# A change to a kernel

A Trainium2 kernel in Tile. Each change is traced through the code before it is run; then its result is given, and at the end why.

## The inputs

From the reference program:

~~~python
D_MODEL = 1024
BATCH = 1
SEQ = 2048
DEPTH = 1
N_HEADS = 8
HEAD_DIM = 64
N_KV_HEADS = 2
GQA_GROUP = N_HEADS // N_KV_HEADS
ATTN_WIDTH = N_HEADS * HEAD_DIM
WINDOW = 128
BLOCK = 128
CONV_WIDTH = D_MODEL - ATTN_WIDTH
CONV_GROUPS = 8
CONV_K = 3
MIX_WIDTH = ATTN_WIDTH + CONV_WIDTH
KV_WIDTH = N_KV_HEADS * HEAD_DIM
IN_COLS = ATTN_WIDTH + 2 * KV_WIDTH + 3 * CONV_WIDTH
D_FF = 4 * D_MODEL
EPS = 1e-6
NEG_INF = -1e30
kernel_name = "hymba_swa_sink_shortconv_relu2"
_drawn_inputs = setup_inputs
def setup_inputs(seed: int = 0) -> dict:
    key = jax.random.key(seed)
    ks = jax.random.split(key, 14)
    f32 = jnp.float32
    def nrm(k, shape, scale):
        return jax.random.normal(k, shape, f32) * scale
    return {
        "x": nrm(ks[0], (BATCH, SEQ, D_MODEL), 1.0),
        "attn_norm_g": 1.0 + nrm(ks[1], (DEPTH, D_MODEL), 0.02),
        "w_in": nrm(ks[2], (DEPTH, D_MODEL, IN_COLS), D_MODEL ** -0.5),
        "q_norm_g": 1.0 + nrm(ks[3], (DEPTH, HEAD_DIM), 0.02),
        "k_norm_g": 1.0 + nrm(ks[4], (DEPTH, HEAD_DIM), 0.02),
        "sinks": nrm(ks[5], (DEPTH, N_HEADS), 0.5),
        "conv_w": nrm(ks[6], (DEPTH, CONV_K, CONV_WIDTH), CONV_K ** -0.5),
        "attn_out_g": 1.0 + nrm(ks[7], (DEPTH, ATTN_WIDTH), 0.02),
        "conv_out_g": 1.0 + nrm(ks[8], (DEPTH, CONV_WIDTH), 0.02),
        "w_out": nrm(ks[9], (DEPTH, MIX_WIDTH, D_MODEL), MIX_WIDTH ** -0.5),
        "mlp_norm_g": 1.0 + nrm(ks[10], (DEPTH, D_MODEL), 0.02),
        "w_up": nrm(ks[11], (DEPTH, D_MODEL, D_FF), D_MODEL ** -0.5),
        "w_down": nrm(ks[12], (DEPTH, D_FF, D_MODEL), D_FF ** -0.5),
    }
def setup_inputs(seed=0):
    import zlib
    import numpy as np
    out = dict(_drawn_inputs(seed))
    spreads = {}
    factors = {'q_norm_g': 4.636,
     'k_norm_g': 5.784,
     'sinks': 64.0,
     'attn_out_g': 75.3,
     'conv_out_g': 77.999,
     'mlp_norm_g': 14.421}
    for name, (base, spread) in spreads.items():
        noise = np.random.default_rng([zlib.crc32(name.encode()), seed]).standard_normal(out[name].shape)
        drawn = base * np.exp(spread * noise) if base else spread * noise
        out[name] = __import__('jax').numpy.asarray(drawn.astype(out[name].dtype))
    for name, factor in factors.items():
        out[name] = (out[name] * factor).astype(out[name].dtype)
    return out
~~~

## The kernel

This version passes the check below. Parts that the changes do not touch are left out, as marked.

~~~python
from contextlib import ExitStack, nullcontext
import concourse.bass as bass
import concourse.tile as tile
from concourse import mybir
from concourse._compat import with_exitstack
F32 = mybir.dt.float32
F32R = mybir.dt.float32r
BF16 = mybir.dt.bfloat16
I32 = mybir.dt.int32
U16 = mybir.dt.uint16
AF = mybir.ActivationFunctionType
ALU = mybir.AluOpType
AX = mybir.AxisListType
ET = mybir.EngineType
P = 128
D = 1024
S = 2048
KD = D // P
HEADS, KVH, DH = 8, 2, 64
GQ = HEADS // KVH
AW = HEADS * DH
CW = D - AW
NCT = CW // P
DFF = 4 * D
# ... lines 25 to 31 left out
CH = 512
NT = CH // P
NCHUNK = S // CH
NAT, NWOP, NW = 5, 4, 4
ORDER = (1, 2, 6, 5, 3, 7, 4)
ORDER_DOWN = (5, 3, 1, 2, 6, 7, 4)
GOES_ON = (2, 3, 4)
AFTER = {1: 2, 5: 3, 7: 4}
BW = 512
NB = BW // P
BLK = NB * BW
NCG = DFF // (2 * P)
NTB = S // (2 * BW)
FIRST = (1, 6, 2)
START = 4
BUNDLE, PRE, PRE_X = 3, 8, 12
LEAD, LEAD_DOWN = 3, 2
NOP = 10
EARLY = 4
# ... lines 51 to 56 stand in the diff
X_EVERY = 2
# ... lines 58 to 82 stand in the diff
    tc: tile.TileContext,
    x: bass.AP,
    attn_norm_g: bass.AP,
    w_in: bass.AP,
    q_norm_g: bass.AP,
    k_norm_g: bass.AP,
    sinks: bass.AP,
    conv_w: bass.AP,
    attn_out_g: bass.AP,
    conv_out_g: bass.AP,
# ... lines 93 to 97 left out
):
    nc = tc.nc
    xf = x[0]
# ... lines 101 to 104 left out
    both_pool = ctx.enter_context(tc.tile_pool(name="both", bufs=1, reuse_waits="tile"))
    wop_ctx = ExitStack()
    wop_pool = wop_ctx.enter_context(tc.tile_pool(name="wops", bufs=1, reuse_waits="tile"))
    mixers_ctx = ExitStack()
# ... lines 109 to 112 left out
    x1_dram = dram.tile([S, D], F32, name="x1_dram")
# ... lines 114 to 116 left out
    fop_dram = [
        [[dram.tile([P, 2, BW], F32, name=f"fop{tb}_{i}_{g}") for g in range(NCG // 2)] for i in range(len(ORDER))]
        for tb in range(NTB)
    ]
    rs_dram = [dram.tile([CH], F32, name=f"rs_dram{c}") for c in range(NCHUNK)]
    wds_dram = [[dram.tile([P, 2, BW], F32, name=f"wds{g}_{i}") for i in range(2)] for g in range(NCG // 2)]
    def bank(tag, name):
        return psum.tile([P, 512], F32, tag=tag, name=name, bufs=BANKS[tag])
    def row(tag, name, bufs, dt=F32):
        return pool.tile([P, D], dt, tag=tag, name=name, bufs=bufs)
# ... lines 127 to 146 left out
    def rsqrt(dst, ms):
        nc.gpsimd.tensor_scalar(ms, ms, EPS, None, op0=ALU.add)
        nc.gpsimd.tensor_tensor(dst, ms, mhalf[:, : ms.shape[1]], op=ALU.pow)
    stage = [0]
    def ahead(i):
        offset = PRIO[stage[0]][i]
        return tc.high_priority(offset=offset) if offset else nullcontext()
    parts_dram = {}
    n_pieces = [2]
    def raw_part(name):
        return pool.tile([P, 2048], F32, tag="raw", name=name, bufs=2)
    def high_low(c, name):
# ... lines 159 to 162 left out
        if name[2:4] == "wo" and c + 1 == NCHUNK:
            in_raw = name[5] == "1"
        if c and in_raw:
            return [pool.tile([P, 2048], F32R, tag="raw", name=f"{name}_{i}", bufs=2) for i in range(2)]
# ... lines 167 to 173 left out
    def load_raw(src_list, name):
        raw = raw_part(f"raw_{name}")
        for dst, src in src_list(raw):
            nc.sync.dma_start(dst, src)
        return raw
    def weights(src_list, c, name, gains=(None,) * 4):
        if c:
            hl = high_low(c, f"w_{name}{c}")
            with tc.high_priority(offset=100) if name == "wo11" and c + 1 == NCHUNK else nullcontext():
# ... lines 183 to 185 left out
        raw = raws.pop(name, None) or load_raw(src_list, name)
        hl = high_low(c, f"w_{name}")
        with ahead(7):
            for i, g in enumerate(gains):
                r = slice(i * 512, (i + 1) * 512)
                if g is None:
                    nc.scalar.copy(hl[0][:, r], raw[:, r])
                    nc.vector.tensor_tensor(hl[1][:, r], raw[:, r], hl[0][:, r].bitcast(F32), op=ALU.subtract)
                else:
                    nc.scalar.activation(hl[0][:, r], raw[:, r], AF.Copy, scale=g)
                    nc.vector.scalar_tensor_tensor(
                        hl[1][:, r], raw[:, r], g, hl[0][:, r].bitcast(F32), op0=ALU.mult, op1=ALU.subtract
                    )
        keep(hl, name)
        return hl
    def cols256(w, c0, pieces=1):
        def src(raw):
            r3 = raw.rearrange("p (k c) -> p k c", k=KD)
            w3 = w[:, c0 : c0 + 256].rearrange("(k p) c -> p k c", p=P)
            n = KD // pieces
            return [(r3[:, i * n : (i + 1) * n], w3[:, i * n : (i + 1) * n]) for i in range(pieces)]
        return src
    last_sum = [None]
    def mm3(ps, st, mv, first, last):
        nc.tensor.matmul(ps, st(0), mv(0), start=first, stop=False)
        nc.tensor.matmul(ps, st(0), mv(1), start=False, stop=False)
        last_sum[0] = nc.tensor.matmul(ps, st(1), mv(0), start=False, stop=last).ins
    def norm_stats(xt, name, rs=None, junk=None):
        if junk is None:
            junk = pool.tile([P, CHP], F32, tag="s2", name=f"junk_{name}", bufs=4)
        junk = junk.bitcast(BF16)[:, :D]
        ss = small.tile([P, 1], F32, tag="ss", name=f"ss_{name}", bufs=2)
        nc.scalar.activation(junk, xt, AF.Square, scale=D**-0.5, accum_out=ss)
        if rs is None:
            rs = small.tile([P, 1], F32, tag="rs", name=f"rs_{name}", bufs=2)
        rsqrt(rs, ss)
        return rs
    def scaled(xt, rs, gb):
        nc.vector.scalar_tensor_tensor(xt, xt, rs, gb, op0=ALU.mult, op1=ALU.mult)
    def norm(xt, gb, name):
        scaled(xt, norm_stats(xt, name), gb)
    def raised(xt, dst, name, tag="tr"):
        for k in range(2):
            pt = bank(tag, f"pt_{name}_{k}")
            for j in range(NB):
                r = slice(j * P, (j + 1) * P)
                nc.tensor.transpose(pt[:, r], xt[:, k, r], ident)
            nc.scalar.copy(dst(k), pt)
            yield
    def load_turned(xb, src, r0, jj):
        for pg in range(4):
            rows = src[r0 : r0 + BW].rearrange("(q i) (k c) -> i k q c", i=TS, k=2)
# ... lines 238 to 241 left out
    def turned(xb, k, dst, g, rs_row):
        nc.vector.transpose(dst, xb[:, k * BW : (k + 1) * BW])
        d3, r3 = dst.rearrange("p (t q) -> p t q", t=NT), rs_row.rearrange("p (q t) -> p t q", t=NT)
        nc.vector.scalar_tensor_tensor(d3, d3, g, r3, op0=ALU.mult, op1=ALU.mult)
    def x_put(tb, t, i, b):
        dst = xop_dram[tb][ORDER.index(i)]
        if tb:
            nc.sync.dma_start(dst[:, t * BW : (t + 1) * BW], b)
        else:
            nc.sync.dma_start(
                dst.rearrange("p (h t c) -> p h t c", h=2, t=NB)[:, :, t], b.rearrange("p (h c) -> p h c", h=2)
# ... lines 253 to 257 left out
    def x_blocks():
        for t in range(NT):
            tags = (("xt", 2), ("xt", 2), ("gb", 1), *((("x1", NT),) * 4), ("xt", 2))[2 * t : 2 * t + 2]
            rows = [row(tag, f"xt_m{c}_{t}", bufs) for c, (tag, bufs) in enumerate(tags)]
            for c, xt in enumerate(rows):
                r = (c * NT + t) * P
                nc.sync.dma_start(xt, x1_dram[r : r + P, :])
            for _ in range(X_WAIT):
                yield
            for c, xt in enumerate(rows):
                r = c * NT + t
                with ahead(12):
                    nc.scalar.activation(xt, xt, AF.Copy, scale=rs_x1[:, r : r + 1])
                for k in range(2):
                    with ahead(12), tc.issue_after(last_sum[0]):
                        pt = bank("tr", f"pt_m{c}_{t}_{k}").rearrange("p (j q) -> p j q", j=NB)
                        b = xt[:, k * BW : (k + 1) * BW]
                        for j in range(NB):
                            nc.tensor.transpose(pt[:, j], b[:, j * P : (j + 1) * P], ident)
                        nc.vector.tensor_tensor(
# ... lines 278 to 280 left out
                            op=ALU.mult,
                        )
                    yield
            b11, b21, b12, b22 = (xt[:, k * BW : (k + 1) * BW] for xt in rows for k in range(2))
            for i, b in ((3, b22), (1, b11), (2, b21)):
                x_put(0, t, i, b)
            yield
            for i, dst, a, b in ((5, b11, b12, b11), (7, b12, b22, b12), (6, b22, b22, b11), (4, b21, b21, b22)):
                with ahead(13):
                    nc.vector.tensor_tensor(dst, a, b, op=ALU.subtract)
                    x_put(0, t, i, dst)
                yield
    def gain_row(g, name):
        gb = row("gb", name, 1)
        nc.sync.dma_start(gb, g[0].partition_broadcast(P))
        return gb
# ... lines 297 to 339 stand in the diff
    def pieces(blk):
        return blk.rearrange("p (k c) -> p k c", k=NB)
    def load_op(src, name, raw=None, early=False):
        place, tag, bufs = (both_pool, "w", NW) if early else (ops, "op", NOP)
        op = place.tile([P, 2, 2, BW], F32R, tag=tag, name=f"op_{name}", bufs=bufs)
        if raw is None:
            raw = op[:, 1].bitcast(F32)
            nc.sync.dma_start(flat(raw), flat(src))
        nc.scalar.copy(op[:, 0], raw)
        nc.vector.tensor_tensor(op[:, 1], raw, op[:, 0].bitcast(F32), op=ALU.subtract)
        return op
    def load_x(tb, p):
        src = xop_dram[tb][ORDER.index(p)].rearrange("p (h k c) -> p h k c", h=2, k=2)
        ops_ = [load_op(src[:, h], f"x{tb}_{p}_{h}", early=p in ORDER[:2]) for h in range(2)]
# ... lines 354 to 356 left out
    def load_up(b, n, i, k):
        c0 = (2 * n + i - 1) * P
        nc.sync.dma_start(pieces(b), wu[(k - 1) * BW : k * BW, c0 : c0 + P].rearrange("(k p) c -> p k c", p=P))
    def split_up(blk, name):
        op = wop_pool.tile([P, 2, NB, P], F32R, tag="wop", name=f"wop_{name}", bufs=NWOP)
        hi, lo = (op[:, i].rearrange("p k c -> p (k c)") for i in range(2))
        splits.append(nc.scalar.copy(hi, blk).ins)
        lows.append(nc.vector.tensor_tensor(lo, blk, hi.bitcast(F32), op=ALU.subtract).ins)
# ... lines 365 to 368 left out
    def begin_mlp():
        xops[0, 1] = load_x(0, 1)
        for i, (m, p) in enumerate(early_ups):
            b = pool.tile([P, CHP], F32, tag="s2", name=f"wu_first{i}", bufs=4)[:, :BW]
# ... lines 373 to 375 left out
    raw0 = [raw_part(f"raw_q{half}") for half in range(2)]
    hl0 = [wop_pool.tile([P, 2, AW], F32R, tag="wop", name=f"w_q0_{k}", bufs=NWOP) for k in range(NWOP)]
    hl0 += [row("x1", f"w_q0_{k}", NT, F32R).rearrange("p (i c) -> p i c", i=2) for k in range(NWOP, KD)]
    h = parts(pool, "h", "a0")
    rs0_both = small.tile([P, 2, NT], F32, name="rs0")
    rs0, rs0_2 = rs0_both[:, 0], rs0_both[:, 1]
    g_rows = pool.tile([P, CHP], F32, tag="s2", name="g_rows", bufs=4)[:KD, :P]
    g_in_all = const.tile([P, KD], F32, name="g_in")
    g_in = [g_in_all[:, k : k + 1] for k in range(KD)]
    KH = KD // 2
    by_k = lambda w: w.rearrange("p (k c) -> p k c", k=KH)
# ... lines 387 to 389 left out
    g_cols = const.tile([P, KD], F32, name="g_cols")
# ... lines 391 to 406 left out
    def keep_q(half):
        d = dram.tile([2, P, 2048], F32, name=f"q{half}")
        parts_dram[f"q{half}"] = [d[i] for i in range(2)]
        for k in range(KH):
            nc.sync.dma_start(
                d[:, :, k * AW : (k + 1) * AW].rearrange("i p c -> p i c"), hl0[half * KH + k].bitcast(F32)
            )
    def first_chunk(first):
        x0 = first.tile([P, NT, D], F32, name="x0")
        def load_x0(k, n):
            r = slice(k * P, (k + n) * P)
            nc.sync.dma_start(x0[:, :, r], xf[:CH, r].rearrange("(t p) c -> p t c", p=P))
        def load_w0(k, n):
            nc.sync.dma_start(
                by_k(raw0[k // KH])[:, k % KH : k % KH + n],
                wi[k * P : (k + n) * P, :AW].rearrange("(k p) c -> p k c", p=P),
            )
        def split0(k):
            raw = by_k(raw0[k // KH])[:, k % KH]
            nc.scalar.copy(hl0[k][:, 0], raw)
            nc.vector.tensor_tensor(hl0[k][:, 1], raw, hl0[k][:, 0].bitcast(F32), op=ALU.subtract)
# ... lines 428 to 431 left out
        def moved(k):
# ... lines 433 to 435 left out
            else:
                nc.vector.tensor_scalar(h[0][:, k], pt, g_in[k], None, op0=ALU.mult)
            nc.vector.scalar_tensor_tensor(
                h[1][:, k], pt, g_in[k], h[0][:, k].bitcast(F32), op0=ALU.mult, op1=ALU.subtract
            )
        def product0(k, order):
            for i, t in order:
                a, b = ((0, 0), (0, 1), (1, 0))[i]
                nc.tensor.matmul(
# ... lines 445 to 448 left out
                    stop=k + i == KD + 1,
# ... lines 450 to 457 left out
        for k in range(2, KD, 2):
# ... lines 459 to 466 left out
        pg = bank("tr", "pg")[:, :KD]
        nc.tensor.transpose(pg, g_rows, ident[:KD, :KD])
# ... lines 469 to 471 left out
        pzs = [bank(tag, f"pz0_0_{t}") for t, tag in enumerate(("mm", "mm", "mm", "tr"))]
        for k in range(KD):
# ... lines 474 to 476 left out
            else:
                nc.scalar.copy(hl0[0][:, 0], by_k(raw0[0])[:, 0])
                moved(0)
                nc.vector.tensor_tensor(hl0[0][:, 1], by_k(raw0[0])[:, 0], hl0[0][:, 0].bitcast(F32), op=ALU.subtract)
            if k == KH - 1:
                raw = load_raw(cols256(wi, AW), "qkv2")
            if k == KD - 1:
                raws["wc0"] = load_raw(cols256(wi, O_C), "wc0")
                load_gains(1)
            if k >= KH:
                norm_stats(x0[:, k - KH], f"a0_{k - KH}", rs0[:, k - KH : k - KH + 1])
            if k + 1 < KD:
# ... lines 489 to 494 left out
            if k + 2 < KD:
                turn(k + 2)
        rs0_in = nc.gpsimd.tensor_tensor(rs0_2, rs0, rs0, op=ALU.mult).ins
        hl = high_low(0, "w_qkv2")
        for i in range(4):
            r = slice(i * 512, (i + 1) * 512)
            nc.scalar.copy(hl[0][:, r], raw[:, r])
            nc.vector.tensor_tensor(hl[1][:, r], raw[:, r], hl[0][:, r].bitcast(F32), op=ALU.subtract)
        keep(hl, "qkv2")
        keep_q(0)
        w4 = [w.rearrange("p (k c) -> p k c", k=KD) for w in hl]
        for t in range(NT):
            nc.scalar.activation(z0[t][:, :AW], pzs[t], AF.Copy, scale=rs0[:, t : t + 1])
        for t in range(NT):
            ps = bank("at", f"pz0_1_{t}")[:, :256]
            hk = lambda s, k, t=t: h[s][:, k, t * P : (t + 1) * P]
            for k in range(KD):
                mm3(ps, lambda s, k=k: hk(s, k), lambda s, k=k: w4[s][:, k, :], k == 0, k == KD - 1)
            z_in.append(nc.scalar.activation(z0[t][:, AW:], ps, AF.Copy, scale=rs0[:, t : t + 1]).ins)
# ... lines 514 to 518 left out
    with tc.tile_pool(name="mix_small", bufs=1) as mix_small, tc.tile_pool(name="mix", bufs=1) as mix:
# ... lines 520 to 524 left out
        def project_qkv(c, h, z):
            z += [zrow(f"z{c}_{t}") for t in range(NT)]
            both = [[by_k(w) for w in weights(None, c, f"q{half}")] for half in range(2)]
            w4 = [w.rearrange("p (k c) -> p k c", k=KD) for w in weights(None, c, "qkv2")]
            for pc, t in ((0, 0), (0, 1), (1, 0), (0, 2), (0, 3), (1, 1), (1, 2), (1, 3)):
# ... lines 530 to 532 left out
                wk = (lambda s, k: w4[s][:, k, :]) if pc else (lambda s, k: both[k // (KD // 2)][s][:, k % (KD // 2), :])
                for k in range(KD):
                    mm3(ps, lambda s, k=k: hk(s, k), lambda s, k=k: wk(s, k), k == 0, k == KD - 1)
                    if (k % 2 or not pc) and k < KD - 1:
                        yield
                nc.scalar.copy(z[t][:, pc * AW : pc * AW + n], ps)
                if pc and not t:
                    qk_norm(c * NT, z[0])
                yield
        for i in range(2):
            nc.gpsimd.memset(row("xt", f"xt_first{i}", 2)[:, :1], 0.0)
        nh = HEADS + KVH
        mix_small.tile([P, 8], F32, name="mix_pad")
        def qk_norm(b, zt):
# ... lines 547 to 551 left out
            nc.vector.tensor_reduce(ssq, sq, axis=AX.X, op=ALU.add)
            rq = mix_small.tile([P, nh], F32, tag="rq", name=f"rq_{nm}", bufs=2)
            rsqrt(rq, ssq)
            nc.vector.tensor_tensor(zqk, zqk, rq[:, :, None].to_broadcast([P, nh, DH]), op=ALU.mult)
            for i, (h0, h1) in enumerate(((0, HEADS), (HEADS, nh))):
                nc.vector.tensor_tensor(
                    zqk[:, h0:h1], zqk[:, h0:h1], g_qk[:, i, None, :].to_broadcast([P, h1 - h0, DH]), op=ALU.mult
                )
        def qk_transpose(b, zt):
            nm = f"b{b}"
            own = b % 2
            lo, hi = slice(0, DH), slice(DH, P)
# ... lines 564 to 570 left out
            for i, (a, o) in enumerate(((lo, hi), (hi, lo))):
                nc.scalar.copy(qt[a, :, i, :], p3[a])
                nc.vector.tensor_tensor(qt[o, :, i, :], p3[a], qt[a, :, i, :].bitcast(F32), op=ALU.subtract)
                nc.scalar.copy(kw[a, i, i, own, :], pk[a])
                nc.scalar.copy(kw[o, 1 - i, i, own, :], pk[a])
# ... lines 576 to 580 left out
        def softmax(b, qt):
# ... lines 582 to 585 left out
            for pr in range(HEADS // 2):
# ... lines 587 to 597 left out
                s2 = sc[:, pr * 2 : pr * 2 + 2, :]
                nc.scalar.copy(s2, ps[:, :, own, :])
                for j in range(2):
                    other = ps[:, j, 1 - own, :] if b else neg.to_broadcast([P, P])
                    nc.vector.copy_predicated(s2[:, j, :], later, other)
# ... lines 603 to 611 left out
            nc.vector.tensor_tensor(es, sink, ngm, op=ALU.add)
            nc.scalar.activation(es, es, AF.Exp)
            nc.vector.tensor_tensor(den, den, es, op=ALU.add)
            nc.vector.reciprocal(den, den)
            nc.vector.tensor_tensor(sc, sc, den[:, :, None].to_broadcast([P, HEADS, P]), op=ALU.mult)
            return sc
        def values(b, zt, v_before, sc, n_fill, fill):
            nm = f"b{b}"
            own = b % 2
            def probabilities(kv):
# ... lines 622 to 629 left out
                nc.scalar.copy(p0[:, 0, :], pt)
# ... lines 631 to 645 left out
            def split_values(v, dst, kv):
                vh = dst[:, :, kv, :]
                nc.scalar.copy(vh, v[:, None, :].to_broadcast([P, 2, DH]))
                nc.vector.tensor_tensor(dst[:, 0, 1 - kv, :], v, vh[:, 0, :].bitcast(F32), op=ALU.subtract)
            with ahead(4):
                if b:
                    nc.gpsimd.tensor_tensor(v_diff, zt[:, O_V:O_B], v_before, op=ALU.subtract)
                for kv in range(KVH):
                    zv = zt[:, O_V + kv * DH : O_V + (kv + 1) * DH]
                    split_values(zv, vz[:, own, kv], kv)
                    if b:
                        with tc.issue_after(z_in[-1]) if b < NT else nullcontext():
# ... lines 658 to 663 left out
            for kv in range(KVH):
                with ahead(5):
                    ps = bank("at", f"po_{nm}_{kv}")
                    po.append(ps)
                    n_mm = 2 * len(pps[kv])
                    for i, (part, vs, pp) in enumerate([(pa, vs, p) for vs, p in pps[kv] for pa in range(2)]):
# ... lines 670 to 673 left out
            with ahead(6):
                o = pool.tile([P, CHP], F32, tag="s2", name=f"o_{nm}", bufs=4)[:, :CH]
                for kv in range(KVH):
                    a, z_ = (slice(kv * DH, (kv + 1) * DH), slice((1 - kv) * DH, (2 - kv) * DH))
                    nc.scalar.copy(o[a], po[kv][z_])
                    nc.vector.tensor_tensor(o[a], po[kv][a], o[a], op=ALU.add)
                at = pool.tile([P, 2, NCT, P], F32R, tag="at", name=f"at_{nm}", bufs=NAT)
                ah, al = (at[:, i].rearrange("p i q -> p (i q)") for i in range(2))
                nc.scalar.copy(ah, o)
                nc.vector.tensor_tensor(al, o, ah.bitcast(F32), op=ALU.subtract)
                nc.scalar.activation(o, o, AF.Square)
                nc.vector.tensor_tensor(o[:, : 2 * P], o[:, : 2 * P], o[:, 2 * P :], op=ALU.add)
                nc.vector.tensor_tensor(o[:, :P], o[:, :P], o[:, P : 2 * P], op=ALU.add)
            return at, o
        def attn_rstd(b, sqa, dst):
            pa = bank("tr", f"pa_b{b}")
            nc.tensor.matmul(pa[:, :1], sqa[:, :P], mean, start=True, stop=True)
            ms = small.tile([P, 1], F32, tag="ms", name=f"ms_b{b}", bufs=2)
            nc.vector.tensor_copy(ms, pa[:, :1])
            rsqrt(dst, ms)
        def conv_pair(c, h, j, yt, ssc):
            nm = f"c{c}_{j}"
            def group(hl, ps, i):
                w4 = [w.rearrange("p (k c) -> p k c", k=KD) for w in hl]
                for k in range(KD):
                    mm3(
                        ps,
                        lambda s, k=k: w4[s][:, k, i * P : (i + 1) * P],
                        lambda s, k=k: h[s][:, k, :],
                        k == 0,
                        k == KD - 1,
                    )
                    if k < KD - 1:
                        yield
            hl = weights(cols256(wi, O_C + j * 256), c, f"wc{j}")
            gc = []
            for i in range(2):
                ps = bank("mm", f"pc_{nm}_{i}")
                yield from group(hl, ps, i)
                g = pool.tile([P, CHP], F32, tag="s2", name=f"u_{nm}_{i}", bufs=4)
                if c:
                    nc.scalar.copy(g[:, 2 : CH + 2], ps)
                else:
                    nc.vector.tensor_tensor(g[:, 2 : CH + 2], ps, rs0_row, op=ALU.mult)
                gc.append(g)
                yield
            hl = weights(cols256(wi, O_X + j * 256), c, f"wx{j}")
            conv = []
            for i in range(2):
                ct = 2 * j + i
                ps = bank("mm", f"px_{nm}_{i}")
                yield from group(hl, ps, i)
                u = gc[i]
                with ahead(10):
                    nc.gpsimd.tensor_copy(u[:, :2], halo[:, ct, :])
                    nc.vector.tensor_tensor(u[:, 2 : CH + 2], ps, u[:, 2 : CH + 2], op=ALU.mult)
                    nc.gpsimd.tensor_copy(halo[:, ct, :], u[:, CH : CH + 2])
                    y = pool.tile([P, CHP], F32, tag="s2", name=f"y_{nm}_{i}", bufs=4)[:, :CH]
                    nc.vector.tensor_scalar(y, u[:, :CH], cw[:, ct, 0:1], None, op0=ALU.mult)
                    for tap in (1, 2):
                        nc.vector.scalar_tensor_tensor(
                            y, u[:, tap : tap + CH], cw[:, ct, tap : tap + 1], y, op0=ALU.mult, op1=ALU.add
                        )
                conv.append(y)
                yield
            hl = weights(cols256(wi, O_B + j * 256), c, f"wb{j}")
            if not c and not j:
                keep_q(1)
            for i in range(2):
                ct = 2 * j + i
                ps = bank("mm", f"pb_{nm}_{i}")
                yield from group(hl, ps, i)
                y = conv[i]
                with ahead(10):
                    nc.vector.tensor_tensor(y, ps, y, op=ALU.mult)
                    yh = wop_pool.tile([P, 2, CH], F32R, tag="wop", name=f"yt_{nm}_{i}", bufs=NWOP)
                    yt.append(yh)
                    nc.scalar.copy(yh[:, 0], y)
                    nc.vector.tensor_tensor(yh[:, 1], y, yh[:, 0].bitcast(F32), op=ALU.subtract)
                    if ct == 0:
                        nc.scalar.activation(ssc, y, AF.Square)
                    else:
                        nc.scalar.activation(y, y, AF.Square)
                        nc.vector.tensor_tensor(ssc, ssc, y, op=ALU.add)
                yield
        ahead_parts = {}
        def out_weights(c, half, dh):
            cs = slice(dh * 512, (dh + 1) * 512)
            def src(raw):
                r3 = raw.rearrange("p (i c) -> p i c", i=NCT)
                if half:
# ... lines 765 to 772 left out
            gains = [g_y[:, half, i : i + 1] for i in range(NCT)]
            return weights(src, c, f"wo{half}{dh}", gains=gains)
        def out_projection(c, half, ys, rs, x1):
            for dh in range(2):
                cs = slice(dh * 512, (dh + 1) * 512)
                hi_first = dh and not half and c + 1 == NCHUNK
                hl = ahead_parts.pop((half, dh), None) or out_weights(c, half, dh)
                if half and dh and c + 1 == NCHUNK:
# ... lines 781 to 783 left out
                if half and not dh:
                    order = sorted(order, key=lambda x: (x[0] == NT - 1, x[1] == NCT - 1))
                pss = {}
                for t, i in order:
                    if not i:
                        pss[t] = bank("mm", f"pout{c}_{half}_{dh}_{t}")
                    ps = pss[t]
                    def y(s, i=i, t=t):
                        return ys[i][:, s, t * P : (t + 1) * P] if half else ys[t][:, s, i, :]
                    if hi_first and t == 0:
                        sums = [(a, 0, k) for k in range(NCT) for a in range(2)] + [(0, 1, k) for k in range(NCT)]
                        for n in range(3 * i, 3 * i + 3):
                            a, s, k = sums[n]
                            nc.tensor.matmul(
                                ps, ys[t][:, a, k, :], w4[s][:, k, :], start=n == 0, stop=n + 1 == len(sums)
                            )
                    else:
                        mm3(ps, y, lambda s, i=i: w4[s][:, i, :], i == 0, i == NCT - 1)
                    if i < NCT - 1:
                        yield
                        continue
                    with ahead(11):
                        nc.vector.scalar_tensor_tensor(
                            x1[t][:, cs], ps, rs[:, t : t + 1], x1[t][:, cs], op0=ALU.mult, op1=ALU.add
                        )
                        if dh and not half:
                            r = (c * NT + t) * P
                            eng = nc.gpsimd if c + 1 == NCHUNK else nc.sync
                            eng.dma_start(x1_dram[r : r + P, :], x1[t])
                            if c + 1 < NCHUNK:
                                norm_stats(x1[t], f"m{c}_{t}", rs_x1[:, c * NT + t : c * NT + t + 1])
                                if t + 1 == NT and c == NCHUNK - 2:
                                    rs_out(c)
                    yield
        def besides(c, before, h, yt, rc, x1, h_next, z_next):
# ... lines 819 to 828 stand in the diff
            for t in range(NT):
                r = (c * NT + t) * P
                xr = row("x1", f"x1_{c}_{t}", NT)
# ... lines 832 to 844 stand in the diff
                    if (i, j) == PC:
                        pc = bank("tr", f"pc{c}")
                        for t in range(NT):
                            nc.tensor.matmul(
                                pc[:, t : t + 1], ssc[:, t * P : (t + 1) * P], mean, start=True, stop=True
                            )
                        ms = mix_small.tile([P, NT], F32, tag="msc", name=f"ms_c{c}", bufs=1)
                        with tc.high_priority(offset=SOON):
                            if c:
                                if c + 1 == NCHUNK:
                                    nc.scalar.copy(ms, pc[:, :NT])
                                else:
                                    nc.vector.tensor_copy(ms, pc[:, :NT])
                                rsqrt(rc, ms)
                            else:
                                nc.vector.tensor_tensor(ms, pc[:, :NT], rs0_2, op=ALU.mult)
                                rsqrt(rc, ms)
                                nc.gpsimd.tensor_tensor(rc, rc, rs0, op=ALU.mult)
            yield from out
            if c + 1 < NCHUNK:
                yield from project_qkv(c + 1, h_next, z_next)
            else:
                begin_mlp()
        def mixers(c, before, h, z):
            last = c + 1 == NCHUNK
            n_fill = FILL[c]
            stage[0] = c
            at, yt, x1, h_next, z_next = [], [], [], [], []
            ra = small.tile([P, NT], F32, tag="ra", name=f"ra{c}", bufs=2)
            rc = small.tile([P, NT], F32, tag="rc", name=f"rc{c}", bufs=2)
            steps = besides(c, before, h, yt, rc, x1, h_next, z_next)
            left = out_projection(c, 0, at, ra, x1)
            spare = (NT - 1) * NCT if last else 0
            def fill(n):
                nonlocal spare
                for _ in range(n):
                    if next(steps, steps) is steps and spare:
                        spare -= 1
                        next(left)
            def scores(t):
                with ahead(0):
                    qt = qk_transpose(c * NT + t, z[t])
                fill(n_fill[t + 1][0])
                with ahead(1):
                    sc = softmax(c * NT + t, qt)
                if t + 1 < NT:
                    with ahead(2):
# ... lines 892 to 898 left out
            for t in range(NT):
                b = c * NT + t
                if t + 1 < NT:
                    sc.append(scores(t + 1))
                fill(n_fill[t + 1][1])
                for late in range(2):
                    if t and late == ((c, t) in LATE_RSTD):
                        with ahead(3):
# ... lines 907 to 910 left out
                at.append(a)
            for _ in steps:
                pass
            def rest():
                for i, _ in enumerate(left):
                    if i == REST:
                        attn_rstd(b, sqa, ra[:, NT - 1 : NT])
                    yield
            return rest(), h_next, z_next
        z = z0
        rs0_at = pool.tile([P, 2, CH], F32, tag="at", name="rs0_row", bufs=NAT)
# ... lines 922 to 928 left out
        nc.scalar.copy(rs0_row, pr)
        with tc.issue_after(rs0_in):
            nc.gpsimd.tensor_scalar(g_qk[:, 0, :], g_qk[:, 0, :], DH**-0.5, None, op0=ALU.mult)
        nsink = const.tile([P, HEADS], F32, name="nsink")
        with tc.issue_after(rs0_in):
            nc.gpsimd.tensor_scalar(nsink, sink, -1.0, None, op0=ALU.mult)
# ... lines 935 to 939 left out
        g_row = [gain_row(attn_norm_g, "g_attn")]
        left = iter(())
        for c in range(NCHUNK):
            left, h, z = mixers(c, left, h, z)
        for _ in left:
            pass
    mixers_ctx.close()
    stage[0] = NCHUNK
    up_ctx = ExitStack()
    ops = ctx.enter_context(tc.tile_pool(name="mlp_ops", bufs=1, side="right", reuse_waits="tile"))
    pool = up_ctx.enter_context(tc.tile_pool(name="mlp_up", bufs=1, reuse_waits="tile"))
    def tt(dst, a, b, op=ALU.subtract):
        nc.gpsimd.tensor_tensor(dst, a, b, op=op)
    def piece(tag, name):
        return pool.tile([P, BW], F32, tag=tag, name=name, bufs=UP_BUFS[tag])
    for tag in ("u2", "f11", "f12", "s1", "s2", "s4", "u4", "st"):
        nc.gpsimd.memset(piece(tag, f"{tag}_first")[:, :1], 0.0)
    nc.gpsimd.memset(pool.tile([P, D], F32, tag="xt", name="xt_m_first", bufs=2)[:, :1], 0.0)
    nc.gpsimd.memset(piece("w", "w_first")[:, :1], 0.0)
    class Weights:
# ... lines 960 to 968 left out
        def piece(self, p, i, k):
            if p not in self.w:
                self.w[p] = self.raw(self.n, i, k)
        def raw(self, n, i, k):
# ... lines 973 to 975 left out
        def sums(self):
# ... lines 977 to 979 left out
            nc.vector.tensor_tensor(w[5], w[7], w[4], op=ALU.add)
# ... lines 981 to 987 left out
    def up_out(n, p, ps, v):
# ... lines 989 to 993 left out
        def tt(dst, a, b, op=ALU.subtract):
            nc.vector.tensor_tensor(dst, a, b, op=op)
        def add(dst, b):
            return nc.vector.tensor_tensor(dst, ps, b, op=ALU.add).ins
# ... lines 998 to 1002 left out
        if p == 1:
            v["u2"] = piece("st" if third else "u2", f"u2_{nm}")
            with tc.issue_after(splits[-1]) if tb == 0 and 2 <= n < START else nullcontext():
                nc.scalar.copy(v["u2"], ps)
# ... lines 1007 to 1011 left out
        elif p == 6:
            add(v["u2"], v["u2"])
        elif p == 5:
            v["u4"] = piece("st" if third else "u4", f"u4_{nm}")
            sums.append(add(v["u4"], v["u2"]))
        elif p == 7:
            add(v["u4"], v["u4"])
            relu2(v["u4"])
            put(4, v["u4"], nc.scalar)
        elif p == 3:
            v["12"] = piece("f12", f"f12_{nm}")
            add(v["12"], v["u2"])
            relu2(v["12"])
            s1 = piece("s1", f"s1_{nm}")
            tt(s1, v["12"], v["u4"], ALU.add)
            put(5, s1, nc.gpsimd)
            v["s2"] = piece("s2", f"s2_{nm}")
            tt(v["s2"], s1, v["11"])
            put(6, v["s2"], nc.gpsimd)
            tt(v["12"], v["11"], v["12"])
            put(7, v["12"], nc.gpsimd)
        else:
            add(v["u2"], v["u2"])
# ... lines 1035 to 1037 left out
            tt(s4, v["u2"], v["s2"])
            put(3, s4, nc.gpsimd)
    def prepare_rest():
        c = NCHUNK - 1
        for t in range(NT):
            nm = f"m{c}_{t}"
            r = c * CH + t * P
            xt = pool.tile([P, D], F32, tag="xt", name=f"xt_{nm}", bufs=2)
            nc.sync.dma_start(xt, x1_dram[r : r + P, :])
            norm_stats(xt, nm, rs_x1[:, r // P : r // P + 1], junk=piece("st", f"junk_{nm}"))
            yield
        rs_out(c)
        rows = pool.tile([P, 2, BW], F32, tag="xt", name="rs_rest", bufs=2)
        for i in range(2):
            nc.sync.dma_start(rows[:, i], rs_dram[2 + i].partition_broadcast(P))
        def fetch(jj, i):
            xb = pool.tile([P, D], F32, tag="xt", name=f"xt_r{i}_{jj}", bufs=2)
            load_turned(xb, x1_dram, (2 + i) * BW, jj)
            return xb
        xb = fetch(0, 0)
        yield
        for jj in range(NB):
            b = {}
            for i in range(2):
                for k in range(2):
                    b[k, i] = piece("st", f"st_m{2 + i}_{jj}_{k}")
                    turned(xb, k, b[k, i], g_cols[:, NB * k + jj : NB * k + jj + 1], rows[:, i])
                    yield
                    yield
                if not i:
                    xb = fetch(jj, 1)
                elif jj + 1 < NB:
                    xb = fetch(jj + 1, 0)
            yield
# ... lines 1072 to 1077 left out
            for _ in range(3):
                yield
            for i, dst, b0, b1 in ((5, b11, b12, b11), (7, b12, b22, b12), (6, b22, b22, b11), (4, b21, b21, b22)):
                tt(dst, b0, b1)
                put(i, dst)
                yield
    seq = []
    def follow(products, between):
        between = iter(between)
        for x in products:
            seq.append(x)
            seq.extend(y for y in (next(between, None),) if y)
# ... lines 1090 to 1108 left out
    assert len(seq) == len(set(seq)) == 7 * NTB * NCG
    uses = {}
    for i, (n, p) in enumerate(seq):
        uses.setdefault((n // NCG, p), []).append(i)
    wts, ps, vs = {}, {}, {}
    others, begin = prepare_rest(), seq.index((BUNDLE - 1, 3))
    wanted = []
    for i, (n, p) in enumerate(seq):
# ... lines 1117 to 1147 left out
    steps = [(p, g) for p in ORDER_DOWN for g in range(NCG // 2)]
    dops, pool_tags = {}, set()
    def ready_down(i):
        if i >= len(steps):
            return
        p, g = steps[i]
        def raw(name):
            tag = "raw" if "raw" in pool_tags else "xt"
            return pool.tile([P, 2, BW], F32, tag=tag, name=f"raw{p}_{g}_{name}", bufs={"raw": 5, "xt": 2}[tag])
        def b(i, k):
            r = raw(f"{i}{k}")
            src = wd[4 * g * P : 4 * (g + 1) * P, (k - 1) * BW : k * BW]
            nc.sync.dma_start(r, src.rearrange("(k i p) c -> i p k c", i=2, p=P)[i - 1])
            return r
        def kept(i):
            r = raw(f"t{i}")
# ... lines 1164 to 1185 left out
        w = load_op(None, f"w{p}_{g}", raw=w, early=early(0))
        x = ORDER_DOWN.index(p)
        dops[i] = [w] + [load_op(fop_dram[tb][x][g], f"f{p}_{tb}_{g}", early=early(1 + tb)) for tb in range(NTB)]
    nc.gpsimd.memset(ops.tile([P, 2, 2, BW], F32R, tag="op", name="op_first", bufs=NOP)[:, 0, 0, :1].bitcast(F32), 0.0)
# ... lines 1190 to 1198 left out
    for i, (n, p) in enumerate(seq):
        tb = n // NCG
        for j in range(LEAD_DOWN):
            if i == len(seq) - NB + j * (NB - 1):
                with tc.issue_after(sums[-1] if j else lows[len(seq) // 2]):
# ... lines 1204 to 1211 left out
        for k in range(NB):
            for j, (a, b) in enumerate(((0, 0), (0, 1), (1, 0))):
# ... lines 1214 to 1222 left out
        if i >= begin:
            next(others, None)
    up_ctx.close()
    wop_ctx.close()
    pool_tags.add("raw")
    pool = ctx.enter_context(tc.tile_pool(name="mlp_down", bufs=1, reuse_waits="tile"))
    for tag in ("x1", "u"):
        nc.gpsimd.memset(pool.tile([P, NB, BW], F32, tag=tag, name=f"{tag}_first", bufs=DOWN_BUFS[tag])[:, 0, :1], 0.0)
    def banks(tb, name):
        tags = (("at",) * 4, ("mm", "mm", "mm", "tr"))[tb]
        return [bank(tag, f"{name}_{j}") for j, tag in enumerate(tags)]
    def block(tag, name):
        return pool.tile([P, NB, BW], F32, tag=tag, name=name, bufs=DOWN_BUFS[tag])
    def add(dst, ps, b):
        for j in range(NB):
            nc.vector.tensor_tensor(dst[:, j], ps[j], b[:, j], op=ALU.add)
    def down_out(tb, p, ps, v):
        def residual(i, k):
            b = block("x1", f"x1_{tb}_{i}{k}")
            r0 = (2 * tb + i - 1) * BW
# ... lines 1243 to 1247 left out
        def put(i, k, b, j):
            r0 = (2 * tb + i - 1) * BW + j * P
            eng = nc.sync if p == ORDER_DOWN[-1] else nc.gpsimd
            eng.dma_start(of[r0 : r0 + P, (k - 1) * BW : k * BW], b[:, j])
        def last(i, k, b):
# ... lines 1253 to 1256 left out
            if ends:
                r0 = (2 * tb + i - 1) * BW + j * P + P
# ... lines 1259 to 1293 left out
    ps, vs = {}, {tb: {} for tb in range(NTB)}
# ... lines 1295 to 1324 left out
def kernel(**inputs):
# ... lines 1326 to 1332 left out
    for name in _INS:
        a = _np.ascontiguousarray(inputs[name])
        arrays[f"in_{name}_dram"] = a
        args.append(nc.dram_tensor(f"in_{name}_dram", a.shape, _mybir.dt.from_np(a.dtype), kind="ExternalInput").ap())
    for i, (shape, dtype) in enumerate(_OUTS):
        dt = _mybir.dt.from_np(_np.dtype(dtype))
        args.append(nc.dram_tensor(f"out_{i}_dram", shape, dt, kind="ExternalOutput").ap())
# ... lines 1340 to 1344 left out
~~~

## The check

Each version is built for the chip and then run in the instruction-level simulator with its race detector on. The run must end, and the outputs must be finite and agree with the reference within bounds. A version can fail by a data race, a semaphore race, a deadlock, NaN or inf, wrong values, a read of memory that it has not written, or a refusal by the build. The simulator fills memory that was never written with NaN and refuses most reads of bytes that still belong to an earlier tile. Tile gives a tile its slot at its first write; tiles of one tag take their slots in the order in which the code first writes them, while other ready work may be reordered; a deadlock over slots is found when the kernel is built.

## Change 1, to the kernel above

~~~diff
--- before.py
+++ after.py
@@ -51,6 +51,7 @@
 DOWN_BUFS = {"u": 2, "x1": 7}
 UP_BUFS = {"w": 17, "u2": 3, "f11": 2, "u4": 2, "f12": 2, "s1": 1, "s2": 1, "s4": 1, "st": 5}
 PC = (2, 1)
+EARLIER = (12, 21, 24, 31, 40)
 CHP = CH + 32
 STEPS = 3
 X_WAIT = 3
@@ -58,25 +59,11 @@
 TS = 32
 REST = 7
 LATER = 190
-LATE_RSTD = (
-    (3, 3),
-    (2, 2),
-)
+LATE_RSTD = ((3, 3), (2, 2))
 SPIN = (5, 2)
 SOON = 330
-PRIO = (
-    (60, 0, 160, -10, 30, 0, 20, -10, -20, 30, 0, 300, 0, 0),
-    (220, -60, -60, -50, 40, 0, 20, 40, -60, 280, 0, 0, 0, 0),
-    (200, 0, 10, -60, 40, 0, 200, -40, 20, 280, 200, 0, 0, 0),
-    (200, 20, 180, 240, 0, 0, 40, 40, 240, 0, 0, 30, 0, 0),
-    (160, 80, 0, 10, 0, 0, 20, -20, -20, 0, 0, 120, 0, 0),
-)
-FILL = (
-    ((14, 15), (9, 9, 11, 8, 1), (9, 6, 8, 8, 2), (10, 11, 9, 8, 4), (13, 10, 7, 6, 1)),
-    ((25, 15), (9, 16, 11, 8, 1), (9, 8, 13, 3, 2), (13, 12, 15, 6, 5), (9, 14, 11, 5, 3)),
-    ((20, 17), (9, 16, 11, 9, 1), (9, 5, 11, 7, 2), (16, 8, 15, 6, 6), (9, 15, 10, 5, 2)),
-    ((27, 6), (9, 9, 5, 6, 3), (6, 7, 7, 5, 5), (8, 13, 8, 7, 8), (11, 3, 10, 3, 2)),
-)
+PRIO = ((60, 0, 160, -10, 30, -120, 10, -10, 0, 0, 0, 300, 0, 0), (220, -60, 0, -50, 40, 0, 20, 40, 0, 0, 0, 0, 0, 0), (200, 0, 10, -60, 40, 0, 200, -40, 0, 0, 200, 0, 0, 0), (200, 20, 180, 240, 0, 0, 40, 40, 0, 0, 0, 30, 0, 0), (160, 80, 0, 10, 0, 0, 20, -20, -20, 0, 0, 120, 0, 0))
+FILL = (((14, 15), (9, 9, 11, 8, 1), (9, 4, 8, 8, 2), (10, 11, 9, 8, 4), (13, 10, 7, 6, 1)), ((25, 15), (9, 16, 11, 7, 1), (9, 8, 13, 3, 3), (13, 12, 15, 6, 5), (9, 14, 11, 5, 4)), ((20, 17), (13, 16, 11, 9, 1), (9, 5, 11, 7, 2), (16, 8, 15, 6, 6), (9, 15, 10, 5, 2)), ((27, 6), (9, 9, 5, 6, 3), (6, 7, 7, 5, 5), (8, 13, 8, 7, 8), (11, 2, 10, 3, 3)))
 @with_exitstack
 def hymba_layer(
     ctx: ExitStack,
@@ -297,43 +284,61 @@
     def parts(pool_, tag, name):
         return [pool_.tile([P, KD, CH], F32R, tag=f"{tag}{s}", name=f"{tag}{s}_{name}", bufs=1) for s in range(2)]
     def prepare(src, r0, gb, dst, name):
-        xs = []
+        xs, places, turned_ = {}, {}, {}
         def fetch(t):
-            xt = row("xt", f"xt_{name}_{t}", 2)
-            nc.sync.dma_start(xt, src[r0 + t * P : r0 + (t + 1) * P, :])
-            return xt
-        def halves(t, xt):
-            planes = [pool.tile([P, CHP], F32, tag="s2", name=f"half_{name}_{t}_{i}", bufs=4) for i in range(2)]
+            xs[t] = row("xt", f"xt_{name}_{t}", 2)
+            nc.sync.dma_start(xs[t], src[r0 + t * P : r0 + (t + 1) * P, :])
+        def halves(t):
+            if t < 2:
+                place = row("x1", f"half_{name}_{t}", NT)
+                places[t] = [place[:, i * BW : (i + 1) * BW] for i in range(2)]
+            else:
+                places[t] = [
+                    pool.tile([P, CHP], F32, tag="s2", name=f"half_{name}_{t}_{i}", bufs=4)[:, :BW] for i in range(2)
+                ]
+            xt = xs[t]
             with ahead(8):
-                scaled(xt, norm_stats(xt, f"{name}_{t}", junk=planes[0]), gb)
+                scaled(xt, norm_stats(xt, f"{name}_{t}", junk=places[t][0]), gb)
                 pairs = xt.bitcast(U16).rearrange("p (c i) -> p i c", i=2)
-                for i, plane in enumerate(planes):
-                    nc.scalar.copy(plane.bitcast(U16)[:, :D], pairs[:, i])
-                out = xt.bitcast(U16).rearrange("p (i k t) -> p i k t", i=2, k=KD)
-                for i, plane in enumerate(planes):
-                    nc.scalar.dma_start_transpose(out[:, i], plane.bitcast(U16)[:, :D])
-            return planes, out
-        def whole(t, planes, turned_):
+                for i, plane in enumerate(places[t]):
+                    nc.scalar.copy(plane.bitcast(U16), pairs[:, i])
+                turned_[t] = xt.bitcast(U16).rearrange("p (i k t) -> p i k t", i=2, k=KD)
+                if t < 2:
+                    out = xt.bitcast(U16).rearrange("p (k t) -> p k t", t=P)
+                    nc.scalar.dma_start_transpose(out, place.bitcast(U16))
+                else:
+                    for i, plane in enumerate(places[t]):
+                        nc.scalar.dma_start_transpose(turned_[t][:, i], plane.bitcast(U16))
+        def whole(t):
             with ahead(9):
-                for n, plane in enumerate(planes):
-                    ks = slice(n * KH, (n + 1) * KH)
-                    raw = plane[:, : KH * P]
+                for n, raw in enumerate(places[t]):
                     pairs = raw.bitcast(U16).rearrange("p (k t i) -> p i k t", k=KH, i=2)
                     for i in range(2):
-                        nc.vector.tensor_copy(pairs[:, i], turned_[:, i, ks])
+                        nc.vector.tensor_copy(pairs[:, i], turned_[t][:, i, n * KH : (n + 1) * KH])
+        def split(t):
+            with ahead(9):
+                for n, raw in enumerate(places[t]):
                     raw = raw.rearrange("p (k t) -> p k t", k=KH)
-                    dh, dl = (d[:, ks, t * P : (t + 1) * P] for d in dst)
+                    dh, dl = (d[:, n * KH : (n + 1) * KH, t * P : (t + 1) * P] for d in dst)
                     nc.scalar.copy(dh, raw)
                     nc.vector.tensor_tensor(dl, raw, dh.bitcast(F32), op=ALU.subtract)
-        xs = [fetch(t) for t in range(2)]
+        fetch(0)
+        fetch(1)
         yield
+        for t in range(2):
+            halves(t)
+            yield
+        for t in range(2):
+            whole(t)
+            fetch(t + 2)
+            yield
+        dst += parts(pool, "h", name)
         for t in range(NT):
-            planes, turned_ = halves(t, xs[t])
-            yield
-            yield
-            whole(t, planes, turned_)
-            if t + 2 < NT:
-                xs.append(fetch(t + 2))
+            split(t)
+            if t < 2:
+                halves(t + 2)
+            if 0 < t < NT - 1:
+                whole(t + 1)
             yield
     def flat(blk):
         return blk.rearrange("p k c -> p (k c)")
@@ -819,10 +824,16 @@
             yield from before
             ssc = mix.tile([P, CH], F32, tag="ssc", name=f"ssc{c}", bufs=1)
             blocks = x_blocks() if c + 1 == NCHUNK else None
+            if c + 1 < NCHUNK:
+                steps = prepare(xf, (c + 1) * CH, g_row[0], h_next, f"a{c + 1}")
+            else:
+                steps = range(PC[0] + 1)
             for j in range(2):
                 for n, _ in enumerate(conv_pair(c, h, j, yt, ssc)):
                     if blocks and n % X_EVERY == 0:
                         next(blocks, None)
+                    if j and not blocks and n in EARLIER:
+                        next(steps)
                     yield
             for _ in blocks or ():
                 pass
@@ -832,13 +843,7 @@
                 nc.sync.dma_start(xr, xf[r : r + P, :])
                 x1.append(xr)
             out = out_projection(c, 1, yt, rc, x1)
-            if c + 1 < NCHUNK:
-                h_next += parts(pool, "h", f"h{c + 1}")
-                steps = prepare(xf, (c + 1) * CH, g_row[0], h_next, f"a{c + 1}")
-            else:
-                steps = range(PC[0] + 1)
             for i, _ in enumerate(steps):
-                yield
                 for j in range(STEPS):
                     next(out, None)
                     yield
~~~

### Trace

1. Hunks, in order.
- Constants: adds `EARLIER = (12, 21, 24, 31, 40)`. `LATE_RSTD` is only reflowed. Some `PRIO` offsets change, and some `FILL` counts change.
- `prepare`: `halves` for t < 2 uses one "x1" tile [128, 1024] in place of two "s2" tiles. The rebuild (`whole`) and the h write (`split`) are separated, and `parts` (tags h0/h1) moves inside.
- `besides`, conv loop: builds `steps` early and advances it in the j = 1 pair at the `EARLIER` counts.
- `besides`, tail: drops the old `h_next += parts(...)` and one `yield` per outer step.

2. Is `next(steps)` legal? In chunk 3 `steps` is a `range`, which is not an iterator. But `blocks` is a generator object there, so `not blocks` is false and the call is skipped. In chunks 0 to 2 `steps` is a generator. One conv pair yields 3 weights x 2 x (7 + 1) = 48 times, so n runs 0..47 and all five counts occur. `prepare` yields once after the two fetches, twice for `halves` and twice for `whole`, which is five. The next resume reaches `dst += parts(...)`, after the last conv read of the old h is traced. `+=` extends the `h_next` list in place, so `project_qkv` sees the tiles. Closed.

3. Shapes for t < 2. Each place is 512 fp32, or 1024 uint16, equal to `pairs[:, i]`. The junk view is 1024 bf16, which equals D. The single transpose reads [128, 2048] uint16 and writes 16 blocks of 128. Blocks 0..7 come from plane 0 and 8..15 from plane 1, matching the `(i k t)` view. The Trainium skill's "DMA: Bandwidth & Descriptors" asks for a 2-byte type, partitions in multiples of 16, an SBUF destination and an HWDGE queue; all hold. These transposes all issue from the scalar queue, so they form one stream. The later rebuild writes `raw` with k = 4, t = 128, i = 2, exactly 1024 uint16, and `split` reads the same bytes. Closed.

4. Slots of "x1" (4). In chunk 0, `hl0[4..7]` sit there; their last read `keep_q(1)` is traced at j = 0, before j = 1. In later chunks `before` has finished with x1 of c - 1. The write order is half_0, half_1, x1_c_0, ..., x1_c_3. The load of x1_c_2 waits for `split(0)` and x1_c_3 for `split(1)`. Can `split(0)` wait for x1_c_2? It needs h0/h1, freed by conv matmuls, which read no x1_c tile. No cycle appears.

5. Slots of "xt" (2) and "s2" (4). `fetch(2)` follows `whole(0)` and `fetch(3)` follows `whole(1)`, so each old tile has its last reader traced. half_2 and half_3 fill four "s2" slots. An `o` tile between them frees after `attn_rstd`, which needs no half tile. An `o` behind them waits for `split(2)`, which needs no `o`. Closed.

6. The dropped `yield` changes step counts. What relies on them? `fill` calls `next(left)` once `steps` is exhausted, in the last chunk only (`spare` = 12). Then `rest` inserts the last `attn_rstd` at `i == REST`, counted from wherever `left` already stands. Other chunks have spare 0, so there item 7 is hit, well before item 15.

7. Count of `besides` yields in chunk 3.
- `before`: chunk 2's `left`, 2 x 16 = 32.
- Two conv pairs: 96.
- Outer loop `range(3)`: formerly 3 x (1 + 3) = 12, now 3 x 3 = 9. Either way 9 items of `out` are consumed.
- `yield from out`: 32 - 9 = 23.
- Total: formerly 163, now 160.

8. Count of fills in chunk 3, each number used once: 27 + 6 = 33; 9 + 9 + 5 + 6 + 3 = 32; 6 + 7 + 7 + 5 + 5 = 30; 8 + 13 + 8 + 7 + 8 = 44; 11 + 2 + 10 + 3 + 3 = 29. The sum is 168, and the old last row is also 29, so 168 again. The calls for `n_fill[0]` and those inside `values` are in left-out lines; single use is an assumption. Chunk 1 supports it: old steps are 32 + 96 + 52 + 48 = 228 against 213 fills, a sensible remainder.

9. Items of `left` consumed early. Formerly 168 - 163 = 5, now 168 - 160 = 8; both are below 12. Do these eight read existing tiles? They fall among the last fills of block t = 3 (2 + 10 + 3 + 3 = 18), when `at[0..2]` exist. Items 0..7 are t = 0 and t = 1, and ra[0] and ra[1] are already written. The t-major order is inferred from `spare = (NT - 1) * NCT`; its definition is left out. That part closes.

10. What of the remaining items? `for i, _ in enumerate(left)` pulls an item before testing `i == REST`.
- Formerly i = 7 corresponded to item 5 + 7 = 12, which is (t 3, i 0). `attn_rstd` was traced there, before item 15.
- Now i = 7 corresponds to item 8 + 7 = 15, which is (t 3, i 3) of dh 0. Pulling it runs the last `mm3` and then `scalar_tensor_tensor(x1[t][:, cs], ps, rs[:, t : t + 1], ...)` with t = 3.

That instruction reads `ra[:, 3:4]`. Only afterwards does `attn_rstd(b, sqa, ra[:, NT - 1 : NT])` write it.

11. Could another line write `ra[:, 3]` earlier? The loop's `attn_rstd` calls run for `if t`, on the preceding block, so they cover columns 0..2; column 3 is left to `rest`. Scheduling cannot turn the pair round, since the dependency is recorded in traced order, as a write after a read. `ra3` is a fresh tile of tag "ra" with two slots, so its slot last belonged to `ra1`. Column 3 then holds the earlier tile's bytes, and the simulator refuses that read.

12. Remaining places. `PC = (2, 1)` is still reached: i = 2 occurs in four outer steps (chunks 0 to 2) and in three (chunk 3), and j = 1 < 3. The `PRIO` edits alter ordering hints only, and its rows keep 14 entries.

13. Forecast. The new buffers and transposes close. The count shift does not: on the printed yields and single use of every `FILL` number, the last block's reciprocal deviation is read one item before it is written, on every schedule. The doubt lies in the left-out fill calls, where one fewer call would restore the order. The expected first failure is a read of bytes not written under that tile.

Verdict before the run: it reads memory that it has not written, or goes out of bounds (chance of passing: 32 in 100).

### Result

The version read memory that it had not written, or went out of bounds.

~~~text
RuntimeError: Attempt to read data for sbuf tensor ra3_5233 (id: 472) accessed memory that's potentially conflicting with
  - ra1_2139 (line 878, id: 194)
~~~

## Trying a fix

Steps 10 and 11 found this fault. The refused read is of `ra3_5233` (id 472); line 878 belongs to `ra1_2139` (id 194), the earlier tile of tag "ra" in that slot. A repair must write column 3 before item 15; the remaining `spare` gives that place exactly, keeping the dropped `yield`.

~~~diff
--- before.py
+++ after.py
@@ -919,5 +919,5 @@
             def rest():
                 for i, _ in enumerate(left):
-                    if i == REST:
+                    if i == (spare if last else REST):
                         attn_rstd(b, sqa, ra[:, NT - 1 : NT])
                     yield
~~~

`spare` starts at 12 and falls once per item taken early, so in chunk 3 the test holds at item 12, before the item 15 read, whatever the left-out fills count. With eight taken it is 4; with the former five it is 7, the old `REST`. Chunks 0 to 2 keep `REST`. No tile is added. The remaining risk is a fault behind this one, in the last chunk's reordered work or the MLP, though the build already succeeded. Chance of passing: 88 in 100.

The patched version passed the check.

The run bears out that with `spare` in the test no read of `ra3` comes before its write, and nothing behind it fails; the patched version was not run on a chip. It cures the fault and gives up no part of the change: by the recount the `attn_rstd` stands at item 12 again. The run does not print the eight early items. The count and the t-major order rest on left-out lines. Chunks 0 to 2 keep `REST`, so no other printed place needs mending.

## Why change 1 failed

Most reads of a tile need a write traced before them; Tile keeps the traced order of the two, so no schedule mends a reversed pair. The rule comes from the code and the message. Before the change nothing but a matching of constants protected these lines: `REST = 7` was exactly what five early items left of the 12 in `spare`.

By the code a chip would be harmed too: chunk 1's factor would scale half of block 3's attention output (not run).

The trace in hindsight. Step 10, resting on the counts of steps 7 to 9, decided it, and step 11 holds as well. Recounted: 160 yields, 168 fills, 8 early items, and 15 for the item at `REST`; chunk 1's former 228 yields and 213 fills also hold. Step 8 assumed single use of each `FILL` number, and step 9 inferred the t-major order from `spare`. The failing run fits both assumptions but prints neither the fill count nor the column. The patched version passes whichever early count holds, so its run does not settle that count either.

To carry over. When a change removes or adds a `yield` in a generator whose steps are rationed by fixed counts, recount yields against fills in every chunk, the last above all. Then check that a writer placed by an item index such as `REST` is still traced before its reader.
